# A change to a kernel

A Trainium2 kernel in Tile. Each change is traced through the code before it is run; then its result is given, and at the end why.

## The inputs

From the reference program:

~~~python
D_MODEL = 1024
BATCH = 1
SEQ = 512
DEPTH = 2
GRID_W = 64
CTX_LEN = 256
MIX_WIDTH = D_MODEL
RET_WIDTH = MIX_WIDTH // 2
POOL_WIDTH = MIX_WIDTH - RET_WIDTH
RET_HEADS = 4
RET_HEAD_DIM = RET_WIDTH // RET_HEADS
RET_CHUNK = 128
POOL_WINDOWS = (2, 4, 8, 16)
POOL_GROUPS = len(POOL_WINDOWS)
POOL_GROUP_DIM = POOL_WIDTH // POOL_GROUPS
IN_PROJ_WIDTH = 4 * RET_WIDTH + POOL_WIDTH
IN_PROJ_SPLITS = (RET_WIDTH, 2 * RET_WIDTH, 3 * RET_WIDTH, 4 * RET_WIDTH)
N_GROUPS = 4
EXPERTS_PER_GROUP = 8
N_EXPERTS = N_GROUPS * EXPERTS_PER_GROUP
TOP_K = 2
EXPERT_FF = D_MODEL // 2
MOE_BLOCK = 128
ROPE_BASE = 10000.0
NORM_EPS = 1e-6
kernel_name = "hybrid_retention_pool_hmoe_dit"
_drawn_inputs = setup_inputs
def setup_inputs(seed: int = 0) -> dict:
    key = jax.random.key(seed)
    ks = jax.random.split(key, 24)
    f32 = jnp.float32
    def nrm(k, shape, scale):
        return jax.random.normal(k, shape, f32) * scale
    gamma0 = 1.0 - 2.0 ** (-5.0 - np.arange(RET_HEADS, dtype=np.float32))
    logit0 = jnp.asarray(np.log(gamma0 / (1.0 - gamma0)), f32)
    return {
        "x": nrm(ks[0], (BATCH, SEQ, D_MODEL), 1.0),
        "c": nrm(ks[1], (BATCH, D_MODEL), 1.0),
        "ctx": nrm(ks[2], (BATCH, CTX_LEN, D_MODEL), 1.0),
        "c_ctx": nrm(ks[3], (D_MODEL,), 1.0),
        "ada_w": nrm(ks[4], (DEPTH, D_MODEL, 6 * D_MODEL), 0.5 * D_MODEL ** -0.5),
        "ada_b": nrm(ks[5], (DEPTH, 6 * D_MODEL), 0.02),
        "norm1_g": 1.0 + nrm(ks[6], (DEPTH, D_MODEL), 0.1),
        "w_in": nrm(ks[7], (DEPTH, D_MODEL, IN_PROJ_WIDTH), D_MODEL ** -0.5),
        "decay_fwd": logit0[None, :] + nrm(ks[8], (DEPTH, RET_HEADS), 0.05),
        "decay_bwd": logit0[None, :] + nrm(ks[9], (DEPTH, RET_HEADS), 0.05),
        "pool_w": nrm(ks[10], (DEPTH, POOL_GROUPS, POOL_GROUP_DIM, POOL_GROUP_DIM), POOL_GROUP_DIM ** -0.5),
        "pool_scale": 1.0 + nrm(ks[11], (DEPTH, POOL_WIDTH), 0.1),
        "w_out": nrm(ks[12], (DEPTH, MIX_WIDTH, D_MODEL), MIX_WIDTH ** -0.5),
        "norm2_g": 1.0 + nrm(ks[13], (DEPTH, D_MODEL), 0.1),
        "router_g_w": nrm(ks[14], (DEPTH, D_MODEL, N_GROUPS), D_MODEL ** -0.5),
        "router_g_b": nrm(ks[15], (DEPTH, N_GROUPS), 0.01),
        "router_e_w": nrm(ks[16], (DEPTH, D_MODEL, N_EXPERTS), D_MODEL ** -0.5),
        "router_e_b": nrm(ks[17], (DEPTH, N_EXPERTS), 0.01),
        "exp_w_gate": nrm(ks[18], (DEPTH, N_EXPERTS, D_MODEL, EXPERT_FF), D_MODEL ** -0.5),
        "exp_w_up": nrm(ks[19], (DEPTH, N_EXPERTS, D_MODEL, EXPERT_FF), D_MODEL ** -0.5),
        "exp_w_down": nrm(ks[20], (DEPTH, N_EXPERTS, EXPERT_FF, D_MODEL), EXPERT_FF ** -0.5),
        "final_norm_g": 1.0 + nrm(ks[21], (D_MODEL,), 0.1),
    }
def setup_inputs(seed=0):
    import zlib
    import numpy as np
    out = dict(_drawn_inputs(seed))
    spreads = {}
    factors = {'router_g_b': 32.017, 'router_e_b': 6.64}
    for name, (base, spread) in spreads.items():
        noise = np.random.default_rng([zlib.crc32(name.encode()), seed]).standard_normal(out[name].shape)
        drawn = base * np.exp(spread * noise) if base else spread * noise
        out[name] = __import__('jax').numpy.asarray(drawn.astype(out[name].dtype))
    for name, factor in factors.items():
        out[name] = (out[name] * factor).astype(out[name].dtype)
    return out
~~~

## The kernel

This version passes the check below. Parts that the changes do not touch are left out, as marked.

~~~python
import math
from contextlib import ExitStack
import concourse.bass as bass
import concourse.tile as tile
from concourse import mybir
from concourse._compat import with_exitstack
F32 = mybir.dt.float32
F16 = mybir.dt.float16
BF16 = mybir.dt.bfloat16
I32 = mybir.dt.int32
AF = mybir.ActivationFunctionType
ALU = mybir.AluOpType
AX = mybir.AxisListType
ET = mybir.EngineType
D = 1024
NLAT = 512
NCTX = 256
DEPTH = 2
H = 4
KC = 8
NE = 32
FF = 512
CAP = 96
WS = 64.0
IWS = 1.0 / WS
VS = 1024.0
EPS = 1e-6
KSC = 128.0 ** -0.5
# ... lines 29 to 35 stand in the diff
    pc = ctx.enter_context(tc.tile_pool(name="const", bufs=1))
    pg = ctx.enter_context(tc.tile_pool(name="g", bufs=NG))
    prw = ctx.enter_context(tc.tile_pool(name="r", bufs=NR))
    pw = ctx.enter_context(tc.tile_pool(name="w", bufs=10))
    ps_ = ctx.enter_context(tc.tile_pool(name="s", bufs=4))
    pp = ctx.enter_context(tc.tile_pool(name="p", bufs=8, space=bass.MemoryType.PSUM))
    pd = ctx.enter_context(tc.tile_pool(name="d", bufs=1, space=bass.MemoryType.DRAM))
    ctx.enter_context(tc.manual_schedule())
    def G(shape, dt, name):
        return pg.tile(shape, dt, name=name, tag="G")
    def R(shape, dt, name):
        return prw.tile(shape, dt, name=name, tag="R")
    def W(shape, dt, name="wt"):
        return pw.tile(shape, dt, name=name, tag="W")
    def S(shape, dt=F32, name="st"):
        return ps_.tile(shape, dt, name=name, tag="S")
    def P(shape, name="pt"):
        return pp.tile(shape, F32, name=name, tag="P")
    V, A, Q, T = nc.vector, nc.scalar, nc.gpsimd, nc.tensor
    modr = [pd.tile([4, 2, D], F32, name=f"modr{l}") for l in range(DEPTH)]
# ... lines 56 to 61 stand in the diff
        return ("win", l, g, hf), a["w_in"][l, g, hf * 512:(hf + 1) * 512, :].rearrange(
            "(c p) f -> p c f", p=128), [128, 4, 512]
    def wout_item(l, n, hf):
        return ("wout", l, n, hf), a["w_out"][l, hf * 512:(hf + 1) * 512, n * 512:(n + 1) * 512].rearrange(
            "(c p) f -> p c f", p=128), [128, 4, 512]
    def exp_item(l, e, m, hf):
        if m < 2:
            src = a[("exp_w_gate", "exp_w_up")[m]][l, e, hf * 512:(hf + 1) * 512, :].rearrange(
                "(c p) f -> p c f", p=128)
            return ("exp", l, e, m, hf), src, [128, 4, 512]
        src = a["exp_w_down"][l, e, hf * 256:(hf + 1) * 256, :].rearrange("(c p) f -> p c f", p=128)
# ... lines 73 to 86 stand in the diff
                items.append(win_item(l, MATS[mi + 1], sub))
            if mi == 4 and sub >= 2:
                items.append(wout_item(l, 0, sub - 2))
            items += [ada_item(*q) for q in ada_plan[l][n]]
        items += [wout_item(l, 1, 0), wout_item(l, 1, 1)]
        ex = [exp_item(l, e, m, hf) for e in range(NE) for m in range(3) for hf in range(2)]
        items += ex[:2]
# ... lines 94 to 96 left out
    st = {"nl": 0, "ng": 0, "depth": 4}
    raws = {}
    def pump():
        while st["nl"] < len(items) and st["nl"] - st["ng"] < st["depth"]:
            key, src, shape = items[st["nl"]]
            t = R(shape, F32, "raw")
            nc.sync.dma_start(out=t, in_=src)
            raws[key] = t
            st["nl"] += 1
    def get(*key):
        assert items[st["ng"]][0] == key, (items[st["ng"]][0], key)
        if key not in raws:
            st["depth"] = max(st["depth"], 1)
            pump()
        t = raws.pop(key)
# ... lines 112 to 133 stand in the diff
        nonlocal o_
        r = cf[:, o_:o_ + n]
        o_ += n
        return r
    ident = cslice(128)
    edge = cslice(64).rearrange("p (g e) -> p g e", g=4)
    iot = cslice(128)
# ... lines 141 to 146 stand in the diff
    cosT = cslice(512)
# ... lines 148 to 154 stand in the diff
    dec = par[:, 656:672]
    V.memset(sel, 0.0)
    A.activation(sel[:, :, 0:2], cv, AF.Silu)
    ones_c = pc.tile([128, 1], F32, name="ones_c")
    V.memset(ones_c, 1.0 / 128.0)
    mhalf = pc.tile([128, 8], F32, name="mhalf")
    V.memset(mhalf, -0.5)
    ones16 = pc.tile([128, 128], F16, name="ones16")
    V.memset(ones16, 1.0)
    tri16 = pc.tile([128, 128], F16, name="tri16")
    dpos = pc.tile([128, 128], F32, name="dpos")
    dneg = pc.tile([128, 128], F32, name="dneg")
    V.tensor_scalar(tri16, dtab, 0.0, None, op0=ALU.is_gt)
# ... lines 168 to 236 stand in the diff
        return t
    def rms(xin, i):
        sq = W([128, D], BF16, "sqj")
        ss = S([128, 1], F32, "ss")
        A.activation(sq, xin, AF.Square, accum_out=ss)
        V.tensor_scalar(ss, ss, 1.0 / D, EPS, op0=ALU.mult, op1=ALU.add)
        Q.tensor_tensor(ss, ss, mhalf[:, 0:1], op=ALU.pow)
        return ss
    def conv_half(t, hi, lo):
        A.activation(hi, t, AF.Copy, scale=WS)
        V.scalar_tensor_tensor(lo, t, WS, hi, op0=ALU.mult, op1=ALU.subtract)
    convs = {}
    def conv_w(kind, l, g, hf):
        if hf == 0:
            convs[kind, l, g] = (G([128, KC, 512], F16, "whi"), G([128, KC, 512], F16, "wlo"))
        hi, lo = convs[kind, l, g]
        t = get(kind, l, g, hf)
        conv_half(t, hi[:, 4 * hf:4 * hf + 4, :], lo[:, 4 * hf:4 * hf + 4, :])
        pump()
    def mm3(o, lh, ll, rh, rl, first, last):
        T.matmul(o, lhsT=lh, rhs=rh, start=first, stop=False)
        T.matmul(o, lhsT=lh, rhs=rl, start=False, stop=False)
        T.matmul(o, lhsT=ll, rhs=rh, start=False, stop=last)
    def split(hi, lo, src, eng=None):
# ... lines 261 to 279 stand in the diff
    def mod_flush(keep=0):
        while len(mod_pend) > keep:
            lo, tmp, hi, eng = mod_pend.pop(0)
            eng.tensor_tensor(lo, tmp, hi, op=ALU.subtract)
    def modulate(l, hT, src, v, c, in_sbuf):
        hTh, hTl, hTc = hT
        n = 512 if v == 0 else 256
        sc = abT[l][:, 8 + c, v:v + 1]
        sh = abT[l][:, c, v:v + 1]
        hi = hTh[:, c, :] if v == 0 else hTc[:, 0, c, :]
        lo = hTl[:, c, :] if v == 0 else hTc[:, 1, c, :]
        if in_sbuf:
            V.tensor_scalar(src, src, sc, sh, op0=ALU.mult, op1=ALU.add)
            A.activation(hi, src, AF.Copy)
            tmp = src
        else:
            tmp = W([128, 512], F32, "hmod")[:, :n]
            V.tensor_scalar(tmp, src, sc, sh, op0=ALU.mult, op1=ALU.add)
# ... lines 298 to 313 stand in the diff
            xx = xtiles[i // 2][:, i % 2, :]
            ss = rms(xx, i0 + i)
            V.tensor_scalar(xx, xx, ss, None, op0=ALU.mult)
    def proj_T(hT, wt, col, do_ctx=True, do_lat=True):
        hTh, hTl, hTc = hT
        hi, lo = wt
        sl = slice(col * 128, (col + 1) * 128)
        pl = pcx = None
        if do_lat:
            pl = P([128, 512], "pjl")
            for c in range(KC):
                mm3(pl, hi[:, c, sl], lo[:, c, sl], hTh[:, c, :], hTl[:, c, :], c == 0, c == KC - 1)
        if do_ctx:
            pcx = P([128, 512], "pjc")[:, 0:256]
# ... lines 328 to 333 stand in the diff
        sl = slice(256, 384)
        for t0, nt in ((0, 4), (4, 2)):
            pv = P([128, 4, 128], "pjv")
            for i in range(nt):
                for c in range(KC):
                    if t0 == 0:
# ... lines 340 to 368 left out
        A.activation(qf, iot, AF.Exp, scale=lg[:, kf:kf + 1], bias=lg[:, kf:kf + 1])
        A.activation(qb, iot, AF.Exp, scale=nlg[:, kb:kb + 1], bias=lg128[:, kb:kb + 1])
        V.tensor_tensor(dm, dm, ident, op=ALU.add)
# ... lines 372 to 376 left out
        for t0, nt in ((0, 4), (4, 2)):
# ... lines 378 to 389 left out
        for dst, k_, t in ((pA[:, 0], f, 4), (pA[:, 1], b, 5), (pA[:, 2], f, 5), (pA[:, 3], b, 4),
                           (pB[:, 0], f, 0), (pC[:, 0], b, 3), (pB[:, 1], f, 1), (pC[:, 1], b, 2),
                           (pB[:, 2], f, 2), (pC[:, 2], b, 1)):
            T.matmul(dst, lhsT=k_[:, t, :], rhs=vt[:, t, :], start=True, stop=True)
        V.tensor_copy(sg_[:, 0:2], pA[:, 0:2])
        add = [(pA[:, 2], pA[:, 3])] + [(pB[:, i], pC[:, i]) for i in range(3)]
        for k_, (af, ab) in enumerate(add):
# ... lines 397 to 404 left out
        for t0, nt in job["segs"]:
# ... lines 406 to 412 left out
        for d, t0, nt in ((0, 0, 4), (1, 0, 4), (0, 5, 1), (1, 4, 1)):
# ... lines 414 to 419 left out
        vt, gt, rt1, sg_ = job["vt"], job["gt"], job["rt1"], job["st"]
        job["sq"], job["og"] = [], []
        for (t0, nt), sw in zip(job["segs"], job["sw"]):
# ... lines 423 to 444 left out
        for (t0, nt), sq in zip(job["segs"], job["sq"]):
# ... lines 446 to 448 left out
        nt = sum(n for _, n in job["segs"])
# ... lines 450 to 455 left out
        for (t0, nt), og in zip(job["segs"], job["og"]):
# ... lines 457 to 465 left out
        nt = 808 if pcx is not None else 528
# ... lines 467 to 476 left out
        for o, n, src, _ in streams:
# ... lines 478 to 488 left out
        for o, n, _, t0 in streams:
# ... lines 490 to 497 left out
    def pool_mm(pf, mix, pwt):
        l, g, cur, streams = pf
        for o, n, _, t0 in streams:
            pq = P([128, 512], "pq")
            T.matmul(pq[:, :n], lhsT=pwt[:, g, :], rhs=cur[:, o:o + n], start=True, stop=True)
            tmp = W([128, 512], F32, "pqs")
# ... lines 504 to 510 stand in the diff
        nc.scalar.dma_start(out=pwt, in_=a["pool_w"][l].rearrange("g c d -> c g d"))
        steps = iter(range(20))
        def sub_work():
            n = next(steps)
            mi, sub = divmod(n, 4)
            if sub < 2 and mi < 4:
                conv_w("win", l, MATS[mi + 1], sub)
            if mi == 4 and sub >= 2:
                conv_w("wout", l, 0, sub - 2)
# ... lines 520 to 532 stand in the diff
            wt = convs.pop(("win", l, h))
            qkt = G([128, 2, 768], F32, "qk")
            vgt = G([128, 2, 768], F32, "vg")
            qt, kt = qkt[:, 0, :], qkt[:, 1, :]
            vt, gt = r3(vgt[:, 0, :]), vgt[:, 1, :]
            prev = job
            job = dict(l=l, h=h, qt=qt, kt=kt, vt=vt, gt=gt, mix=mix, segs=segs, ctx_out=ctx_out)
            pl, pcx = proj_T(hT, wt, 1)
# ... lines 541 to 549 stand in the diff
                ret_mean(prev)
# ... lines 551 to 560 stand in the diff
            ret_scores(job)
# ... lines 562 to 567 stand in the diff
    def out_and_route(l, mix, job, nt):
        mh, ml, mc = mix
        nv = 2 if nt > 4 else 1
        wts = [convs.pop(("wout", l, 0))]
        rt = Route(l, nt)
        h2 = []
        rows = []
# ... lines 575 to 577 left out
        XS = {}
        def y_mm(i, n, chunks, last):
            hi, lo = wts[n]
            if (i, n) not in pys:
                pys[i, n] = [P([128, 512], "py"), 0]
            pyt, k = pys[i, n]
            for c in chunks:
                if i < 4:
                    ah, al = mh[:, c, i * 128:(i + 1) * 128], ml[:, c, i * 128:(i + 1) * 128]
                else:
                    ah, al = (mc[:, q, c, (i - 4) * 128:(i - 3) * 128] for q in range(2))
                k += 1
                mm3(pyt, ah, al, hi[:, c, :], lo[:, c, :], k == 1, k == KC)
            pys[i, n][1] = k
        def load_x(j):
# ... lines 593 to 606 stand in the diff
            xx = XS[i // 2][:, i % 2, :]
            ss = rms(xx, i)
            nc.scalar.dma_start(out=xs[l][i * 128:(i + 1) * 128, :], in_=xx)
            ht = h2[i // 2]
            hs = []
# ... lines 612 to 619 stand in the diff
        def rt_tr(i):
            h2f = h2f_t.pop(i)
            hbs = []
            for q in range(2):
                pt = P([128, 4, 128], "h2p")
                for m in range(4):
                    c = 4 * q + m
                    T.transpose(pt[:, m, :], h2f[q][:, m * 128:(m + 1) * 128], ident)
                hb = W([128, 512], F32, "h2T")
                (A.copy if q else V.tensor_copy)(hb, pt.rearrange("p m n -> p (m n)"))
                hbs.append(hb)
            hb_t[i] = hbs
        def rt_mm(i):
            hbs = hb_t.pop(i)
            pr = P([128, 512], "prl")
            for c in range(KC):
# ... lines 636 to 676 stand in the diff
            ada_columns()
        rt_tr(nt - 1)
        rt_mm(nt - 1)
        return h2, rt
    class Route:
        def __init__(self, l, nt):
            self.nt = nt
            self.tmp = G([128, nt, 220], F32, "rtmp")
# ... lines 685 to 690 left out
        def batch(self, i0, i1):
            nt = i1 - i0
            tmp = self.tmp[:, i0:i1]
# ... lines 694 to 814 left out
        hi, lo = w
# ... lines 816 to 822 left out
        A.activation(sg, pg_, AF.Silu, scale=IWS)
        return sg
    def act_up(pu, sg):
        V.scalar_tensor_tensor(sg, pu, IWS, sg, op0=ALU.mult, op1=ALU.mult)
        at = W([128, 2, 4, CAP], F16, "at")
# ... lines 828 to 831 left out
        hi, lo = w
# ... lines 833 to 838 left out
    def gate_rows(yg, sv, g2r, nv):
# ... lines 840 to 842 left out
        for n in range(2):
            sl = slice(n * 512, (n + 1) * 512)
            gn = yg[0:CAP, 1, sl]
# ... lines 846 to 860 left out
    def conv_e(l, e, m, hf):
        if hf == 0:
            shp = [128, KC, 512] if m < 2 else [128, 4, 1024]
            convs[l, e, m] = (G(shp, F16, "whi"), G(shp, F16, "wlo"))
        hi, lo = convs[l, e, m]
        t = get("exp", l, e, m, hf)
# ... lines 867 to 873 stand in the diff
        def prep(e):
            pe = W([128, nt, CAP], F16, "pe")
            make_sel(pe, posm[:, :, e:e + 1], nt)
            pes[e] = pe
        def front_x(e):
            return gather(h2, pes[e], nt)
        def front_v(e):
            pe = pes.pop(e)
# ... lines 882 to 895 left out
        for e in range(NE):
# ... lines 897 to 901 left out
            yg = G([128, 2, D], F32, "ye")
            if sv is not None:
                gs = gate_rows(yg, sv, g2r, nv)
            pgt = P([128, 4, CAP], "pgate")
            gate_up(convs.pop((l, e, 0)), xe, pgt)
            sg = act_gate(pgt)
# ... lines 908 to 916 stand in the diff
            if sv is None:
                sv, si = front_v(e)
                rt.overflow()
                gs = gate_rows(yg, sv, g2r, nv)
            if nx:
# ... lines 922 to 927 stand in the diff
                sv, si = front_v(e + 1)
                conv_e(l, e + 1, 2, 0)
                conv_e(l, e + 1, 2, 1)
        _, vals = nc.values_load_multi_w_load_instructions(
            rt.novi[0:1, 0:1], engines=mybir.ALL_ENGINES, min_val=0, max_val=16)
        nov = vals[0]
        bc = pc.tile([128, 6], F32, name=f"bc{l}")
        eix = pc.tile([1, 1], I32, name=f"eix{l}")
        V.memset(bc[:, 0:1], -1.0)
        with tc.If(nov > 0):
            with tc.For_i(0, nov) as _i:
# ... lines 939 to 969 left out
                for m in range(3):
                    shp = [128, KC, 512] if m < 2 else [128, 4, 1024]
                    hi, lo = G(shp, F16, "whi"), G(shp, F16, "wlo")
                    nm = ("exp_w_gate", "exp_w_up", "exp_w_down")[m]
                    rr, k_ = (512, 4) if m < 2 else (256, 2)
                    for hf in range(2):
                        raw = rawb.rearrange("p (c n) -> p c n", c=k_)
# ... lines 977 to 986 left out
                yg = G([128, 2, D], F32, "ye")
                gs = gate_rows(yg, sv, g2r, nv)
                down(ws[2], at, sv, yg[:, 0, :])
                scatter(l, yg, si, gs, V)
    rev32 = pc.tile([128, 32], F32, name="rev32")
# ... lines 992 to 1014 stand in the diff
    for j in range(3):
        t = G([128, 2, D], F32, "x")
        for i2 in range(2):
            i = 2 * j + i2
            (nc.scalar if i2 else nc.sync).dma_start(out=t[:, i2, :], in_=xs[0][i * 128:(i + 1) * 128, :])
# ... lines 1020 to 1040 stand in the diff
    ident = np.eye(128, dtype=f)
    inv = (f(10000.0) ** (-np.arange(32, dtype=f) / f(32))).astype(f)
    t = np.arange(512)
    rows, cols = (t // 64).astype(f), (t % 64).astype(f)
    blk, j = p // 32, p % 32
    pos = np.where((blk < 2)[:, None], rows[None, :], cols[None, :]).astype(f)
    ang = (pos * inv[j][:, None]).astype(f)
    cos, sin = np.cos(ang).astype(f), np.sin(ang).astype(f)
    sin = sin * np.where(blk % 2 == 0, f(-1), f(1))[:, None]
    edge = np.ones((4, 16), f)
    for g, w in enumerate(WINS):
        h = w // 2
        for i in range(h):
            edge[g, i] = f(w) / f(h + i)
        for i in range(1, h):
            edge[g, 16 - i] = f(w) / f(h + i)
    edge = np.broadcast_to(edge.reshape(1, 64), (128, 64))
    iot = np.broadcast_to(np.arange(128, dtype=f)[None], (128, 128))
    iot32 = np.broadcast_to(np.arange(32, dtype=f)[None], (128, 32))
# ... lines 1060 to 1091 stand in the diff
    psc = g["pool_scale"].reshape(DEPTH, 4, 128).transpose(2, 0, 1).reshape(128, 8)
    dec = np.stack([g["decay_fwd"], g["decay_bwd"]], axis=1).reshape(1, 16)
    o["par"] = np.ascontiguousarray(np.concatenate(
        [rw, np.broadcast_to(rb, (128, 72)), psc, np.broadcast_to(dec, (128, 16))], axis=1))
    o["fng"] = g["final_norm_g"]
# ... lines 1097 to 1111 left out
~~~

## The check

Each version is built for the chip and then run in the instruction-level simulator with its race detector on. The run must end, and the outputs must be finite and agree with the reference within bounds. A version can fail by a data race, a semaphore race, a deadlock, NaN or inf, wrong values, a read of memory that it has not written, or a refusal by the build. The simulator fills memory that was never written with NaN and refuses most reads of bytes that still belong to an earlier tile. Tile gives a tile its slot at its first write; tiles of one tag take their slots in the order in which the code first writes them, while other ready work may be reordered; a deadlock over slots is found when the kernel is built.

## Change 1, to the kernel above

~~~diff
--- before.py
+++ after.py
@@ -29,7 +29,7 @@
 WINS = (2, 4, 8, 16)
 NG = 14
 NR = 7
-CF0 = 491
+CF0 = 503
 @with_exitstack
 def kernel_body(ctx: ExitStack, tc: tile.TileContext, a: dict, out: bass.AP):
     nc = tc.nc
@@ -56,6 +56,8 @@
     xs = [pd.tile([6 * 128, D], F32, name=f"xs{l}") for l in range(DEPTH)]
     items = []
     def ada_item(l, s, c):
+        if s == 0:
+            return ("ada", l, s, c), a["ada0"][l, c], [128, 2, 2, 512]
         return ("ada", l, s, c), a["ada_w"][l, :, s * 2048:(s + 1) * 2048].rearrange(
             "(p c) f -> p c f", c=KC)[:, c, :], [128, 2048]
     def win_item(l, g, hf):
@@ -73,14 +75,18 @@
         return ("exp", l, e, m, hf), src, [128, 2, 1024]
     MATS = [4, 0, 1, 2, 3]
     ak = [(0, s, c) for s in (1, 2) for c in range(KC)]
+    ak += [(1, 0, c) for c in range(KC)]
     ada_plan = [[[ak.pop(0)] if ak else [] for _ in range(20)]]
-    ada_gap = [(1, 0, c) for c in range(KC)]
+    ada_gap = ak
     ak = [(1, s, c) for s in (1, 2) for c in range(KC)]
     ada_pre = [ak.pop(0) for _ in range(4)]
     ada_plan.append([[ak.pop(0)] if ak else [] for _ in range(20)])
     for l in range(DEPTH):
-        items += [win_item(l, 4, 0), win_item(l, 4, 1)]
-        items += [ada_item(*q) for q in ([(0, 0, c) for c in range(KC)], ada_pre)[l]]
+        if l:
+            items += [win_item(l, 4, 0), win_item(l, 4, 1)] + [ada_item(*q) for q in ada_pre]
+        else:
+            for hf in range(2):
+                items += [win_item(0, 4, hf)] + [ada_item(0, 0, 4 * hf + c) for c in range(4)]
         for n in range(20):
             mi, sub = divmod(n, 4)
             if sub < 2 and mi < 4:
@@ -112,22 +118,22 @@
         st["ng"] += 1
         return t
     cf = pc.tile([128, a["cf"].shape[1]], F32, name="cf")
-    cv = pc.tile([128, KC, 2], F32, name="cv")
+    cvt = pc.tile([128, 64], F32, name="cv")
+    cv = cvt[:, 0:16].rearrange("p (c v) -> p c v", v=2)
+    adac = cvt[:, 16:64].rearrange("p (l k c) -> p l k c", l=2, k=3)
     sel = pc.tile([128, KC, 32], F32, name="sel")
     x_src = a["x"][0]
     c_src = a["ctx"][0]
     def x_tile_src(i):
         return x_src[i * 128:(i + 1) * 128, :] if i < 4 else c_src[(i - 4) * 128:(i - 3) * 128, :]
-    nc.sync.dma_start(out=cv, in_=a["cvec"])
+    nc.sync.dma_start(out=cvt, in_=a["cvec"])
     xt = []
-    for j in range(3):
+    for j in range(2):
         t = G([128, 2, D], F32, "x")
-        for i2 in range(2):
-            (nc.sync if i2 else nc.scalar).dma_start(out=t[:, i2, :], in_=x_tile_src(2 * j + i2))
+        nc.sync.dma_start(out=t, in_=x_src[j * 256:(j + 1) * 256, :].rearrange("(t p) d -> p t d", p=128))
         xt.append(t)
-        if j == 0:
-            nc.scalar.dma_start(out=cf[:, 0:CF0], in_=a["cf"][:, 0:CF0])
-    st["depth"] = NR
+    nc.sync.dma_start(out=cf[:, 0:CF0], in_=a["cf"][:, 0:CF0])
+    st["depth"] = 5
     pump()
     o_ = 0
     def cslice(n):
@@ -141,6 +147,7 @@
     iot32 = cslice(32)
     tokv = cslice(6)
     oneadd = cslice(3)
+    colsel = cslice(12)
     pcol = cslice(2)
     dtab = cslice(128)
     assert o_ == CF0
@@ -148,7 +155,6 @@
     sinT = cslice(512)
     assert o_ == a["cf"].shape[1]
     par = pc.tile([128, a["par"].shape[1]], F32, name="par")
-    nc.scalar.dma_start(out=par, in_=a["par"])
     rw = par[:, 0:2 * KC * 36].rearrange("p (l c n) -> p l c n", l=2, c=KC)
     rb = par[:, 576:576 + 72].rearrange("p (l n) -> p l n", l=2)
     psc = par[:, 648:656].rearrange("p (l g) -> p l g", l=2)
@@ -168,69 +174,89 @@
     V.tensor_scalar(dpos, dtab, 0.0, None, op0=ALU.max)
     V.tensor_scalar(dneg, dtab, -1.0, 0.0, op0=ALU.mult, op1=ALU.max)
     lg = pc.tile([128, 16], F32, name="lg")
-    lgx = pc.tile([128, 4, 16], F32, name="lgx")
-    u, z, z2, acc = (lgx[:, i, :] for i in range(4))
-    V.tensor_scalar(u, dec, -1.0, None, op0=ALU.mult)
-    V.tensor_tensor(u, u, dec, op=ALU.max)
-    A.activation(u, u, AF.Exp, scale=-1.0)
-    V.tensor_scalar(z, u, 2.0, None, op0=ALU.add)
-    V.reciprocal(z, z)
-    V.tensor_tensor(z, z, u, op=ALU.mult)
-    V.tensor_tensor(z2, z, z, op=ALU.mult)
-    V.memset(acc, 1.0 / 19.0)
-    for n in range(17, 0, -2):
-        V.tensor_tensor(acc, acc, z2, op=ALU.mult)
-        V.tensor_scalar(acc, acc, 1.0 / n, None, op0=ALU.add)
-    V.tensor_tensor(acc, acc, z, op=ALU.mult)
-    V.tensor_scalar(lg, dec, 0.0, None, op0=ALU.min)
-    V.scalar_tensor_tensor(lg, acc, -2.0, lg, op0=ALU.mult, op1=ALU.add)
     nlg = pc.tile([128, 16], F32, name="nlg")
-    V.tensor_scalar(nlg, lg, -1.0, None, op0=ALU.mult)
     lg128 = pc.tile([128, 16], F32, name="lg128")
-    V.tensor_scalar(lg128, lg, 128.0, None, op0=ALU.mult)
     cdec = pc.tile([128, 16], F32, name="cdec")
-    A.activation(cdec, lg128, AF.Exp)
     kdec = pc.tile([128, 16], F32, name="kdec")
-    for j in range(4):
-        V.tensor_scalar(kdec[:, 4 * j:4 * j + 4], lg[:, 4 * j:4 * j + 4], pcol[:, j % 2:j % 2 + 1], None, op0=ALU.mult)
-    A.activation(kdec, kdec, AF.Exp)
+    def decay_tables():
+        lgx = pc.tile([128, 4, 16], F32, name="lgx")
+        u, z, z2, acc = (lgx[:, i, :] for i in range(4))
+        V.tensor_scalar(u, dec, -1.0, None, op0=ALU.mult)
+        V.tensor_tensor(u, u, dec, op=ALU.max)
+        A.activation(u, u, AF.Exp, scale=-1.0)
+        V.tensor_scalar(z, u, 2.0, None, op0=ALU.add)
+        V.reciprocal(z, z)
+        V.tensor_tensor(z, z, u, op=ALU.mult)
+        V.tensor_tensor(z2, z, z, op=ALU.mult)
+        V.memset(acc, 1.0 / 19.0)
+        for n in range(17, 0, -2):
+            V.tensor_tensor(acc, acc, z2, op=ALU.mult)
+            V.tensor_scalar(acc, acc, 1.0 / n, None, op0=ALU.add)
+        V.tensor_tensor(acc, acc, z, op=ALU.mult)
+        V.tensor_scalar(lg, dec, 0.0, None, op0=ALU.min)
+        V.scalar_tensor_tensor(lg, acc, -2.0, lg, op0=ALU.mult, op1=ALU.add)
+        V.tensor_scalar(nlg, lg, -1.0, None, op0=ALU.mult)
+        V.tensor_scalar(lg128, lg, 128.0, None, op0=ALU.mult)
+        A.activation(cdec, lg128, AF.Exp)
+        for j in range(4):
+            V.tensor_scalar(kdec[:, 4 * j:4 * j + 4], lg[:, 4 * j:4 * j + 4], pcol[:, j % 2:j % 2 + 1], None, op0=ALU.mult)
+        A.activation(kdec, kdec, AF.Exp)
     abT = [pc.tile([128, 16, 2], F32, name=f"abT{l}") for l in range(DEPTH)]
     adaps = {}
     ada_late = []
+    adabg = {}
+    def ada_begin(l, s):
+        bt = W([128, 512], F32, "adab")
+        nc.sync.dma_start(out=bt, in_=a["adab"][l, s - 1])
+        gt = W([128, 512], F32, "adag")
+        nc.sync.dma_start(out=gt, in_=a["gm"][l, s - 1])
+        adabg[l, s] = (bt, gt)
     def ada_chunk(l, s, c):
-        if c == 0:
-            bt = W([128, 512], F32, "adab")
-            nc.sync.dma_start(out=bt, in_=a["adab"][l, s])
-            gt = W([128, 512], F32, "adag")
-            nc.sync.dma_start(out=gt, in_=a["gm"][l, s])
-            adaps[l, s] = (P([128, 512], "adap"), bt, gt)
+        hf = c // 4
+        first, last = (c % 4 == 0, c % 4 == 3) if s == 0 else (c == 0, c == KC - 1)
+        if first:
+            adaps[l, s] = P([128, 512], "adap")
+        if s and c == KC - 2:
+            ada_begin(l, s)
+        pt = adaps[l, s]
         raw = get("ada", l, s, c)
-        pt, bt, gt = adaps[l, s]
         for j in range(4):
-            T.matmul(pt[32 * j:32 * j + 32, :], lhsT=sel[:, c, :], rhs=raw[:, j * 512:(j + 1) * 512],
-                     start=(c == 0), stop=(c == KC - 1))
+            if s == 0:
+                lhs, rhs = sel[:, 2 * (c % 4) + j // 2, :], raw[:, j // 2, j % 2, :]
+            else:
+                lhs, rhs = sel[:, c, :], raw[:, j * 512:(j + 1) * 512]
+            T.matmul(pt[32 * j:32 * j + 32, :], lhsT=lhs, rhs=rhs, start=first, stop=last)
         pump()
-        if c < KC - 1:
+        if not last:
             return
         del adaps[l, s]
+        if s == 0:
+            bt = W([128, 512], F32, "adab")
+            V.tensor_copy(bt, pt)
+            ada_late.append((l, hf, bt))
+            return
+        bt, gt = adabg.pop((l, s))
         V.tensor_tensor(bt, pt, bt, op=ALU.add)
         V.scalar_tensor_tensor(bt, bt, oneadd[:, s:s + 1], gt, op0=ALU.add, op1=ALU.mult)
-        if s == 0:
-            ada_late.append((l, bt))
-        else:
-            for j in range(4):
-                sec = 2 * (s - 1) + j // 2
-                nc.sync.dma_start(out=modr[l][sec, :, (j % 2) * 512:(j % 2 + 1) * 512],
-                                  in_=bt[32 * j:32 * j + 2, :])
+        for j in range(4):
+            sec = 2 * (s - 1) + j // 2
+            nc.sync.dma_start(out=modr[l][sec, :, (j % 2) * 512:(j % 2 + 1) * 512],
+                              in_=bt[32 * j:32 * j + 2, :])
     def ada_columns():
         while ada_late:
-            l, bt = ada_late.pop()
-            for j in range(4):
-                tp = P([128, 4, 32], "abp")
-                for m in range(4):
-                    T.transpose(tp[:, m, :], bt[32 * j:32 * j + 32, m * 128:(m + 1) * 128],
-                                ident[32 * j:32 * j + 32, 32 * j:32 * j + 32])
-                V.tensor_copy(abT[l][:, 4 * j:4 * j + 4, :], tp[:, :, 0:2])
+            l, hf, bt = ada_late.pop(0)
+            tp = P([128, 2, 4, 2], "abp")
+            for m in range(4):
+                T.matmul(tp[:, :, m, :], lhsT=bt[:, m * 128:(m + 1) * 128], rhs=colsel[:, 0:4],
+                         start=True, stop=True)
+            ab = abT[l].rearrange("p (s h m) v -> p s h m v", s=2, h=2)
+            for sec in range(2):
+                o = ab[:, sec, hf]
+                V.tensor_tensor(o, tp[:, sec], adac[:, l, sec, 4 * hf:4 * hf + 4].unsqueeze(2).to_broadcast([128, 4, 2]),
+                                op=ALU.add)
+                if sec:
+                    V.scalar_tensor_tensor(o, o, 1.0, adac[:, l, 2, 4 * hf:4 * hf + 4].unsqueeze(2).to_broadcast(
+                        [128, 4, 2]), op0=ALU.add, op1=ALU.mult)
     def mod_rows(l, sec, nv=2, tmp_=True):
         t = (R if tmp_ else G)([128, nv, D], F32, "modrow")
         nc.scalar.dma_start(out=t, in_=modr[l][sec, 0:nv].unsqueeze(0).to_broadcast([128, nv, D]))
@@ -261,19 +287,14 @@
         A.activation(hi, src, AF.Copy)
         (eng or V).tensor_tensor(lo, src, hi, op=ALU.subtract)
     SEGS = ((0, 0, 4), (1, 4, 2))
-    def x_transpose(xtiles, v):
-        _, t0, nt = SEGS[v]
-        tt = [G([128, 4, 512], F32, "xTl") for _ in range(2)] if v == 0 else [G([128, KC, 256], F32, "xTc")]
-        outs = {}
-        for c in range(KC):
+    def x_transpose(xtiles, v, chunks, dst):
+        nt = SEGS[v][2]
+        for c in chunks:
             pt = P([128, 512], "xT")
             for i in range(nt):
                 T.transpose(pt[:, i * 128:(i + 1) * 128],
-                            xtiles[(t0 + i) // 2][:, (t0 + i) % 2, c * 128:(c + 1) * 128], ident)
-            dst = tt[c // 4][:, c % 4, :] if v == 0 else tt[0][:, c, :]
-            A.copy(dst, pt[:, :nt * 128])
-            outs[v, c] = dst
-        return outs
+                            xtiles[i // 2][:, i % 2, c * 128:(c + 1) * 128], ident)
+            A.copy(dst[c // 4][:, c % 4, :nt * 128] if v == 0 else dst[0][:, c, :], pt[:, :nt * 128])
     def alloc_hT():
         return (G([128, KC, 512], F16, "hTh"), G([128, KC, 512], F16, "hTl"), G([128, 2, KC, 256], F16, "hTc"))
     mod_pend = []
@@ -298,16 +319,17 @@
             A.activation(hi, src, AF.Identity, scale=sc, bias=sh)
         mod_pend.append((lo, tmp, hi, Q if c % 2 else V))
         mod_flush(2)
-    def x_transpose_mod(l, xtiles, hT):
-        for v, t0, nt in SEGS:
-            for c0 in (0, 4):
-                pts = [P([128, 512], "xT") for _ in range(4)]
-                for i in range(nt):
-                    for c in range(c0, c0 + 4):
-                        T.transpose(pts[c - c0][:, i * 128:(i + 1) * 128],
-                                    xtiles[(t0 + i) // 2][:, (t0 + i) % 2, c * 128:(c + 1) * 128], ident)
-                for c in range(c0, c0 + 4):
-                    modulate(l, hT, pts[c - c0][:, :nt * 128], v, c, False)
+    def x_transpose_mod(l, xtiles, hT, v):
+        nt = SEGS[v][2]
+        gs_ = 4 if v == 0 else 2
+        for c0 in range(0, KC, gs_):
+            pts = [P([128, 512], "xT") for _ in range(gs_)]
+            for i in range(nt):
+                for c in range(c0, c0 + gs_):
+                    T.transpose(pts[c - c0][:, i * 128:(i + 1) * 128],
+                                xtiles[i // 2][:, i % 2, c * 128:(c + 1) * 128], ident)
+            for c in range(c0, c0 + gs_):
+                modulate(l, hT, pts[c - c0][:, :nt * 128], v, c, False)
         mod_flush()
     def norm_in_place(xtiles, i0=0):
         for i in range(2 * len(xtiles)):
@@ -328,6 +350,12 @@
             for c in range(KC):
                 mm3(pcx, hi[:, c, sl], lo[:, c, sl], hTc[:, 0, c, :], hTc[:, 1, c, :], c == 0, c == KC - 1)
         return pl, pcx
+    def pool_lat(hT, wt, pls, chunks):
+        hi, lo = wt
+        for c in chunks:
+            for g in range(4):
+                sl = slice(g * 128, (g + 1) * 128)
+                mm3(pls[g], hi[:, c, sl], lo[:, c, sl], hT[0][:, c, :], hT[1][:, c, :], c == 0, c == KC - 1)
     def proj_v(hT, wt, vt):
         hTh, hTl, hTc = hT
         hi, lo = wt
@@ -504,7 +532,7 @@
             V.tensor_scalar(tmp[:, :n], pq[:, :n], psc[:, l, g:g + 1], None, op0=ALU.mult)
             hi, lo = mix_dst(mix, 4 + g, t0, n)
             split(hi, lo, tmp[:, :n], Q)
-    def mixer(l, hT, ctx_out):
+    def mixer(l, hT, ctx_out, pls):
         mix = (G([128, KC, 512], F16, "mixh"), G([128, KC, 512], F16, "mixl"),
                G([128, 2, KC, 256], F16, "mixc") if ctx_out else None)
         pwt = W([128, 4, 128], F32, "pwt")
@@ -520,13 +548,26 @@
             for q in ada_plan[l][n]:
                 ada_chunk(*q)
         wt = convs.pop(("win", l, 4))
-        back = None
+        backs = []
+        fronts = [lambda pcx, g=g: backs.append(pool_front(l, g, pls[g], pcx)) for g in range(4)]
+        pcs = [None] * 4
         for g in range(4):
-            pl, pcx = proj_T(hT, wt, g, do_ctx=ctx_out)
-            if back:
-                pool_mm(back, mix, pwt)
-            back = pool_front(l, g, pl, pcx)
+            if ctx_out:
+                pcs[g] = proj_T(hT, wt, g, do_lat=False)[1]
+            if g == 2:
+                if ctx_out:
+                    pool_mm(backs.pop(0), mix, pwt)
+                    fronts[2](pcs[2])
+            elif g < 2:
+                fronts[g](pcs[g])
             sub_work()
+        def pool_step(h, sub):
+            if h == 0:
+                if backs:
+                    pool_mm(backs.pop(0), mix, pwt)
+                k = sub + (3 if ctx_out else 2)
+                if k < 4:
+                    fronts[k](pcs[k])
         segs = ((0, 4), (4, 2)) if ctx_out else ((0, 4),)
         job = None
         for h in range(H):
@@ -541,9 +582,7 @@
             if prev:
                 ret_o(prev)
             rope_out(pl, pcx, kt, IWS * KSC)
-            if back:
-                pool_mm(back, mix, pwt)
-                back = None
+            pool_step(h, 0)
             sub_work()
             pl, pcx = proj_T(hT, wt, 0, do_ctx=ctx_out)
             if prev:
@@ -551,10 +590,12 @@
             rope_out(pl, pcx, qt, IWS)
             ret_k(job)
             job["dtb"] = ret_tables(l, h)
+            pool_step(h, 1)
             sub_work()
             proj_v(hT, wt, vt)
             if prev:
                 ret_out(prev)
+            pool_step(h, 2)
             sub_work()
             pl, pcx = proj_T(hT, wt, 3, do_ctx=ctx_out)
             ret_kv(job)
@@ -562,6 +603,7 @@
             A.activation(gt[:, 0:512], pl, AF.Silu, scale=IWS)
             if ctx_out:
                 A.activation(gt[:, 512:768], pcx, AF.Silu, scale=IWS)
+            pool_step(h, 3)
             ada_columns()
             sub_work()
         return mix, job
@@ -593,14 +635,14 @@
             xx = G([128, 2, D], F32, "xr")
             src = (x_src, c_src)[j // 2][(j % 2) * 256:(j % 2) * 256 + 256, :] if l == 0 else \
                 xs[0][j * 256:(j + 1) * 256, :]
-            nc.scalar.dma_start(out=xx, in_=src.rearrange("(t p) d -> p t d", p=128))
+            nc.sync.dma_start(out=xx, in_=src.rearrange("(t p) d -> p t d", p=128))
             XS[j] = xx
         def resid(i, n, eng):
             v = 0 if i < 4 else 1
             pyt = pys.pop((i, n))[0]
             xx = XS[i // 2][:, i % 2, :]
             tmp = W([128, 512], F32, "ytmp")
-            V.tensor_tensor(tmp, pyt, rows[0][:, v, n * 512:(n + 1) * 512], op=ALU.mult)
+            V.tensor_tensor(tmp, pyt, rows[v][0][:, n * 512:(n + 1) * 512], op=ALU.mult)
             eng.tensor_tensor(xx[:, n * 512:(n + 1) * 512], xx[:, n * 512:(n + 1) * 512], tmp, op=ALU.add)
         def norm2(i):
             v = 0 if i < 4 else 1
@@ -612,8 +654,8 @@
             for n in range(2):
                 sl = slice(n * 512, (n + 1) * 512)
                 hf_ = W([128, 512], F32, "h2f")
-                V.scalar_tensor_tensor(hf_, xx[:, sl], ss, rows[2][:, v, sl], op0=ALU.mult, op1=ALU.mult)
-                V.tensor_tensor(hf_, hf_, rows[1][:, v, sl], op=ALU.add)
+                V.scalar_tensor_tensor(hf_, xx[:, sl], ss, rows[v][2][:, sl], op0=ALU.mult, op1=ALU.mult)
+                V.tensor_tensor(hf_, hf_, rows[v][1][:, sl], op=ALU.add)
                 split(ht[:, 0, i % 2, sl], ht[:, 1, i % 2, sl], hf_, Q)
                 hs.append(hf_)
             h2f_t[i] = hs
@@ -636,41 +678,54 @@
                 T.matmul(pr[:, 0:36], lhsT=hbs[c // 4][:, (c % 4) * 128:(c % 4 + 1) * 128], rhs=rw[:, l, c, :],
                          start=(c == 0), stop=(c == KC - 1))
             V.tensor_tensor(rt.L[:, i, :], pr[:, 0:36], rb[:, l, :], op=ALU.add)
+        def load_rows(v):
+            g1 = R([128, D], F32, "modrow")
+            t = R([128, 2, D], F32, "modrow")
+            nc.scalar.dma_start(out=g1, in_=modr[l][0, v].unsqueeze(0).to_broadcast([128, D]))
+            nc.scalar.dma_start(out=t, in_=modr[l][1:3, v].unsqueeze(0).to_broadcast([128, 2, D]))
+            rows.append((g1, t[:, 0], t[:, 1]))
         first = [4, 5, 6, 7, 0, 1, 2]
-        rows.append(mod_rows(l, 0, nv))
-        for j in range(nt // 2):
-            load_x(j)
         ret_o(job)
+        load_rows(0)
+        load_x(0)
+        conv_w("wout", l, 1, 0)
         y_mm(0, 0, first, False)
         ret_mean(job)
         ada_columns()
-        conv_w("wout", l, 1, 0)
+        conv_w("wout", l, 1, 1)
+        load_x(1)
+        wts.append(convs.pop(("wout", l, 1)))
         y_mm(1, 0, first, False)
         ret_out(job)
-        conv_w("wout", l, 1, 1)
-        wts.append(convs.pop(("wout", l, 1)))
-        y_mm(2, 0, first, False)
-        rows.append(mod_rows(l, 1, nv))
-        rows.append(mod_rows(l, 2, nv))
-        h2 += [G([128, 2, 2, D], F16, f"h2_{j}") for j in range(nt // 2)]
-        for i in range(nt):
-            y_mm(i, 0, [3] if i < 3 else range(KC), True)
-            resid(i, 0, Q)
-        conv_e(l, 0, 0, 0)
-        conv_e(l, 0, 0, 1)
+        y_mm(0, 1, first, False)
+        st["depth"] = NR - 2
         for i in range(nt):
             lastt = i == nt - 1
-            y_mm(i, 1, range(KC), True)
-            if i >= 2:
-                rt_mm(i - 2)
+            if i % 2 == 0:
+                h2.append(G([128, 2, 2, D], F16, f"h2_{i // 2}"))
+            y_mm(i, 0, [3] if i < 2 else range(KC), True)
             if lastt:
                 rt.batch(0, nt - 2)
+            resid(i, 0, Q)
+            if i == 2:
+                conv_e(l, 0, 0, 0)
+                conv_e(l, 0, 0, 1)
+            half = 0 if i == 0 else 4
+            if half:
+                y_mm(i, 1, range(half), False)
+                rt_tr(i - 1)
+            y_mm(i, 1, range(half, KC) if i else [3], True)
             resid(i, 1, V if lastt else Q)
-            if i >= 1:
-                rt_tr(i - 1)
+            if i:
+                rt_mm(i - 1)
             norm2(i)
-        rt_mm(nt - 2)
+            if i % 2 and nt > i + 3:
+                load_x(i // 2 + 2)
+            if i == 3 and nt > 4:
+                load_rows(1)
+        st["depth"] = NR
         rt.positions()
+        pump()
         if l == 0:
             for q in ada_gap:
                 ada_chunk(*q)
@@ -867,7 +922,7 @@
         k_ = 4 if m < 2 else 2
         conv_half(t, hi[:, k_ * hf:k_ * hf + k_, :], lo[:, k_ * hf:k_ * hf + k_, :])
         pump()
-    def moe(l, h2, rt, nt):
+    def moe(l, h2, rt, nt, post_load=None):
         nv = 2 if nt > 4 else 1
         posm, v4 = rt.posm, rt.v4
         pes = {}
@@ -908,9 +963,6 @@
             if nx:
                 conv_e(l, e + 1, 0, 0)
                 conv_e(l, e + 1, 0, 1)
-            elif l == 0:
-                conv_w("win", 1, 4, 0)
-                conv_w("win", 1, 4, 1)
             put = P([128, 4, CAP], "pup")
             gate_up(convs.pop((l, e, 1)), xe, put)
             at = act_up(put, sg)
@@ -922,6 +974,11 @@
                 conv_e(l, e + 1, 1, 0)
                 xe = front_x(e + 1)
                 conv_e(l, e + 1, 1, 1)
+            elif l == 0:
+                conv_w("win", 1, 4, 0)
+                conv_w("win", 1, 4, 1)
+            else:
+                post_load()
             down(convs.pop((l, e, 2)), at, sv, yg[:, 0, :])
             scatter(l, yg, si, gs, Q if nx else V)
             if nx:
@@ -992,23 +1049,40 @@
     V.tensor_scalar(rev32, iot32, -1.0, 32.0, op0=ALU.mult, op1=ALU.add)
     iot1 = pc.tile([128, CAP], F16, name="iot1")
     V.tensor_scalar(iot1, iot[:, 0:CAP], 1.0, None, op0=ALU.add)
+    xc = G([128, 2, D], F32, "x")
+    nc.sync.dma_start(out=xc, in_=c_src.rearrange("(t p) d -> p t d", p=128))
+    st["depth"] = NR
+    pump()
+    norm_in_place(xt)
+    xT = [G([128, 4, 512], F32, "xTl") for _ in range(2)]
+    x_transpose(xt, 0, range(4), xT)
     conv_w("win", 0, 4, 0)
-    norm_in_place(xt[0:2], 0)
-    conv_w("win", 0, 4, 1)
-    xT = x_transpose(xt, 0)
-    norm_in_place(xt[2:3], 4)
+    x_transpose(xt, 0, range(4, KC), xT)
+    hT = alloc_hT()
+    wt = convs["win", 0, 4]
+    pls = [P([128, 512], "pjl") for _ in range(4)]
+    for hf in range(2):
+        for c in range(4 * hf, 4 * hf + 4):
+            ada_chunk(0, 0, c)
+        ada_columns()
+        for c in range(4 * hf, 4 * hf + 4):
+            modulate(0, hT, xT[hf][:, c % 4, :], 0, c, True)
+        mod_flush()
+        pool_lat(hT, wt, pls, range(4 * hf, 4 * hf + 4))
+        if hf == 0:
+            conv_w("win", 0, 4, 1)
+            norm_in_place([xc], 4)
+            xTc = G([128, KC, 256], F32, "xTc")
+            x_transpose([xc], 1, range(KC), [xTc])
+        else:
+            nc.sync.dma_start(out=par, in_=a["par"])
+            nc.sync.dma_start(out=cf[:, CF0:], in_=a["cf"][:, CF0:])
     for c in range(KC):
-        ada_chunk(0, 0, c)
-    xT.update(x_transpose(xt, 1))
-    ada_columns()
-    nc.scalar.dma_start(out=cf[:, CF0:], in_=a["cf"][:, CF0:])
-    hT = alloc_hT()
-    for v in range(2):
-        for c in range(KC):
-            modulate(0, hT, xT[v, c], v, c, True)
+        modulate(0, hT, xTc[:, c, :], 1, c, True)
     mod_flush()
+    decay_tables()
     st["depth"] = 4
-    mix, job = mixer(0, hT, True)
+    mix, job = mixer(0, hT, True, pls)
     h2, rt = out_and_route(0, mix, job, 6)
     moe(0, h2, rt, 6)
     xt = []
@@ -1020,21 +1094,30 @@
         xt.append(t)
     for q in ada_pre:
         ada_chunk(*q)
-    norm_in_place(xt)
+    norm_in_place(xt[:2])
     hT = alloc_hT()
-    x_transpose_mod(1, xt, hT)
+    x_transpose_mod(1, xt[:2], hT, 0)
+    norm_in_place(xt[2:], 4)
+    pls = [P([128, 512], "pjl") for _ in range(4)]
+    pool_lat(hT, convs["win", 1, 4], pls, range(KC))
+    x_transpose_mod(1, xt[2:], hT, 1)
     st["depth"] = 4
-    mix, job = mixer(1, hT, False)
+    mix, job = mixer(1, hT, False, pls)
     h2, rt = out_and_route(1, mix, job, 4)
-    moe(1, h2, rt, 4)
-    fg = G([128, D], F32, "fg")
-    nc.scalar.dma_start(out=fg, in_=a["fng"].unsqueeze(0).to_broadcast([128, D]))
+    fg = []
+    def load_fg():
+        fg.append(G([128, D], F32, "fg"))
+        nc.scalar.dma_start(out=fg[0], in_=a["fng"].unsqueeze(0).to_broadcast([128, D]))
+    moe(1, h2, rt, 4, load_fg)
+    xf = []
     for i in range(4):
         xx = G([128, D], F32, "xf")
-        (nc.sync if i % 2 else nc.scalar).dma_start(out=xx, in_=xs[1][i * 128:(i + 1) * 128, :])
+        (nc.scalar if i % 2 else nc.sync).dma_start(out=xx, in_=xs[1][i * 128:(i + 1) * 128, :])
+        xf.append(xx)
+    for i, xx in enumerate(xf):
         ss = rms(xx, i)
-        V.scalar_tensor_tensor(xx, xx, ss, fg, op0=ALU.mult, op1=ALU.mult)
-        (nc.sync if i % 2 else nc.scalar).dma_start(out=out[0, i * 128:(i + 1) * 128, :], in_=xx)
+        V.scalar_tensor_tensor(xx, xx, ss, fg[0], op0=ALU.mult, op1=ALU.mult)
+        nc.sync.dma_start(out=out[0, i * 128:(i + 1) * 128, :], in_=xx)
 def _constants(np):
     f = np.float32
     p = np.arange(128)
@@ -1060,32 +1143,39 @@
     tokv = (np.arange(6)[None, :] * 128 + p[:, None] + 1).astype(f)
     oneadd = np.zeros((128, 3), f)
     q = p // 32
-    oneadd[:, 0] = (q >= 2)
+    colsel = np.zeros((128, 12), f)
+    for r in range(4):
+        for v in range(2):
+            colsel[32 * r + v, 2 * (r % 2) + v] = 1
     oneadd[:, 2] = (q < 2)
     pcol = np.stack([127 - p, p], axis=1).astype(f)
     dt = (np.arange(128)[None, :] - p[:, None]).astype(f)
-    return np.concatenate([ident, edge, iot, iot32, tokv, oneadd, pcol, dt, cos, sin], axis=1).astype(f)
+    return np.concatenate([ident, edge, iot, iot32, tokv, oneadd, colsel, pcol, dt, cos, sin], axis=1).astype(f)
 def _arrays(inputs):
     import numpy as np
     g = {k: np.ascontiguousarray(v) for k, v in inputs.items()}
     f = np.float32
     o = {n: g[n] for n in ("x", "ctx", "ada_w", "pool_w", "w_out", "exp_w_gate", "exp_w_up", "exp_w_down")}
     o["cf"] = _constants(np)
-    o["cvec"] = np.ascontiguousarray(
-        np.stack([g["c"].reshape(128, KC), g["c_ctx"].reshape(128, KC)], axis=2))
+    b0 = g["ada_b"][:, 0:2048].reshape(DEPTH, 2, KC, 128)
+    gn = g["norm1_g"].reshape(DEPTH, 1, KC, 128)
+    adac = np.concatenate([b0, gn], axis=1).transpose(3, 0, 1, 2).reshape(128, 48)
+    cs = np.stack([g["c"].reshape(128, KC), g["c_ctx"].reshape(128, KC)], axis=2).reshape(128, 16)
+    o["cvec"] = np.ascontiguousarray(np.concatenate([cs, adac], axis=1))
     w = g["w_in"].reshape(DEPTH, D, 5, 4, 128)
     heads = w[:, :, 0:4].transpose(0, 3, 1, 2, 4).reshape(DEPTH, 4, D, 512)
     pool = w[:, :, 4].reshape(DEPTH, 1, D, 512)
     o["w_in"] = np.ascontiguousarray(np.concatenate([heads, pool], axis=1))
     b = g["ada_b"].reshape(DEPTH, 3, 4, 1, 512)
-    adab = np.zeros((DEPTH, 3, 4, 32, 512), f)
-    adab[:, :, :, 0:2] = b
-    o["adab"] = adab.reshape(DEPTH, 3, 128, 512)
-    gm = np.ones((DEPTH, 3, 4, 32, 512), f)
-    gm[:, 0, 2:4] = g["norm1_g"].reshape(DEPTH, 2, 1, 512)
-    gm[:, 2, 0:2] = g["norm2_g"].reshape(DEPTH, 2, 1, 512)
-    gm[:, 1, 0:2] = f(IWS)
-    o["gm"] = gm.reshape(DEPTH, 3, 128, 512)
+    adab = np.zeros((DEPTH, 2, 4, 32, 512), f)
+    gm = np.ones((DEPTH, 2, 4, 32, 512), f)
+    adab[:, :, :, 0:2] = b[:, 1:3]
+    gm[:, 1, 0:2] = g["norm2_g"].reshape(DEPTH, 2, 1, 512)
+    gm[:, 0, 0:2] = f(IWS)
+    a0 = g["ada_w"][:, :, 0:2048].reshape(DEPTH, 128, 4, 2, 2, 2, 512)
+    o["ada0"] = np.ascontiguousarray(a0.transpose(0, 5, 2, 1, 3, 4, 6)).reshape(DEPTH, KC, 128, 2, 2, 512)
+    o["adab"] = adab.reshape(DEPTH, 2, 128, 512)
+    o["gm"] = gm.reshape(DEPTH, 2, 128, 512)
     rw = np.concatenate([g["router_g_w"], g["router_e_w"]], axis=2)
     rw = rw.reshape(DEPTH, KC, 128, 36).transpose(2, 0, 1, 3).reshape(128, -1)
     rb = np.concatenate([g["router_g_b"], g["router_e_b"]], axis=1).reshape(1, 72)
~~~

### Trace

1. The diff in order.
- `CF0` 491 to 503, with a new `colsel` of 12 columns.
- `ada_item` for s=0 reads a new array `ada0`, as [128,2,2,512].
- The `items` order, `ada_plan` and `ada_gap` change.
- `cv` becomes `cvt` with `adac`; x loads become two latent tiles plus a later `xc`; `par` loads later.
- The decay tables move into `decay_tables()`.
- `ada_chunk` and `ada_columns` are rewritten (tags P and W).
- `x_transpose`, `x_transpose_mod` and `pool_lat` change; `pls` holds four P tiles.
- The mixer defers the pool fronts.
- `out_and_route` is re-ordered, with `load_rows` (tag R) and new depths.
- `moe` gains `post_load`; the host arrays are re-laid.

2. Does the `get` order match `items`? For layer 0, `items` hold win(0,4,0), ada c=0..3, win(0,4,1), ada c=4..7. The code calls `conv_w("win",0,4,0)`, then at hf=0 chunks 0..3 and `conv_w(...,1)`, then chunks 4..7, which matches. `ak` holds 16+8=24 entries; 20 are popped into the plan, and `ada_gap = ak` keeps (1,0,4..7) before `ak` is rebound. Chunks (1,0,0..3) run at n=16..19. In `out_and_route` the gets are wout 1/0, wout 1/1, exp 0/0/0, exp 0/0/1, then the gap. That is the order printed up to `ex[:2]`; lines 94-96, which place the gap, are left out and unchanged. At e=31 the win conversions move after the last `exp` get, still in sequence, so the assert holds.

3. Is the ada arithmetic right? `a0` splits the row as p*8+2a+b and the column as (s, h, 512). The transpose gives chunk 4h+a with [p, b, s, 512]. The matmul takes `sel[:, 2*(c%4)+j//2]` with `raw[:, j//2, j%2]`, so b=j//2 and s=j%2. For c=0, j=3 this is row p*8+1, section 1. `start` is at c%4==0 and `stop` at c%4==3. Partials for b=0 and b=1 lie at 32j. `colsel[32r+v, 2*(r%2)+v]=1` sums r=0,2 into section 0 and r=1,3 into section 1. `tp[f,s,m,v]` is then feature hf*512+m*128+f, and `abT` column 8s+4h+m fits. Bias and gain come from `adac[p,l,k,c]`, laid out by `transpose(3,0,1,2)`. Section 1 gives (1+scale)*g, as `modulate` reads.

4. Are unwritten values read there? `V.memset(sel, 0.0)` zeroes the other 30 columns, so every partition of `pt` is written before `V.tensor_copy(bt, pt)`. Each `tp` matmul is a lone group with start; per the Trainium skill's PSUM page, start clears bits and not data, so the four column sets of one bank survive. The output AP is [128,2,2] strided against a moving operand of 4 columns: the counts agree, though no printed line shows the builder's shape rule. That remains a small residual.

5. Constants: 128+64+128+32+6+3+12+2+128=503, and `cslice` takes `colsel` between `oneadd` and `pcol`, as the concat does. `adab` and `gm` shrink to s=1,2 and are indexed `s - 1`; norm2 sits at [:,1,0:2] and IWS at [:,0,0:2]. Consistent.

6. Is `par` read too early? `dec` is read only inside `decay_tables()`, called after `nc.sync.dma_start(out=par...)`. `rw`, `rb` and `psc` are used in the mixer and later. `cf[:, CF0:]` is loaded in hf=1, before `rope_out`. Tile orders each load against its readers.

7. PSUM slots (8). Prefix: four `pls`, plus adap, abp or transpose tiles that drain at once. Layer 0, g=3: pls[3], pcs[3] and adap live, then pl and pcx make 5, and `pool_step(0,0)` adds pq before `fronts[3]` frees two. Layer 1: adap spans `ada_pre`, with four `pts` making 5; then four `pls` and two `pts` make 7. All below 8.

8. Pool steps. Layer 0: fronts 0, 1, 2 with mm 0 at g=2; then h=0 does mm 1, front 3, mm 2, mm 3. Layer 1: fronts 0, 1, then mm 0, front 2, mm 1, front 3, mm 2, mm 3. All four run once. Two results now wait at once where one did. Their tag is in left-out lines; if it is W, the old bt and gt, formerly held through all eight chunks, are now taken only at c=6 (n=6, after mm 3 in layer 0), which offsets it. If it is G, the sum cannot be formed.

9. G slots (14) in `out_and_route`, nt=6. Just before `conv_e` at i=2: mix 3, wout 4, xr1, xr2, h2_0, rtmp = 11 (xr0 is released after `norm2(1)`). `conv_e` makes 13, and h2_1 in `norm2(2)` makes 14. At i=4 h2_2 needs a slot; xr1 is released after `norm2(3)`, and mixh and mixl after the last `y_mm` of i=3, so 12. It fits, with nothing to spare at h2_1.

10. R slots (7). `load_rows(0)` takes 2 beside depth 4, then `NR - 2` = 5, sum 7. `load_rows(1)` comes after `norm2(3)`, the last reader of rows 0, so two slots free before two are asked for. Depth returns to 7 and `pump()` runs after the last `norm2`, when rows 1 also free. No cycle.

11. Router order. At i, `rt_tr(i-1)` and `rt_mm(i-1)`; at i=5 `batch(0,4)` has rows 0..3 from i=1..4. `rt_mm(4)` follows in the loop, and tile 5 after it. `y_mm` chunks: 7+[3] for (0,0), (1,0) and (0,1); 4+4 for the rest; 8 each, so stop falls on k=8. `load_x(2)` runs at i=1 only for nt=6, and `rows[1]` exists before i=4.

12. Accumulation in `pool_lat`: start c=0, stop c=7, four own banks, `hi` chunk c<4 written by `conv_w` hf 0 before use and the rest by hf 1. `hTc` is written before `mixer`. `load_fg` holds one G slot at the last expert of layer 1, where `h2` has two tiles rather than three and no win pair waits, so there is room.

13. Weighing. Arithmetic, orders and the countable slots close. The riskiest new access is `h2_1` at the full G pool, closed by the release of xr0 after its store in `norm2(1)`. The doubled pool results in hidden lines and the strided matmul output remain the doubts, a slot deadlock being likeliest if it fails. The forecast is a pass.

Verdict before the run: it passes the check (chance of passing: 73 in 100).

### Result

The version passed the check.

## Why change 1 passed

A near version deadlocked:

~~~text
DeadlockException: Deadlock detected!
Tile pgx_16380 (needed by I-16317, BassTileConditionalBlock from kernel.py::987) is waiting for a slot of tag 'P' of pool 'p' (bufs=8); only 1 of that tag's slots is held (by adap_16244), but this control-flow block can't start until as many are free as its body uses.
If the tiles on a line above must be live at the same time, raise bufs= for their tag or give some of them another tag.
  line 1195, in kernel: with tile.TileContext(nc) as tc:
~~~

From that version to this one (the hunks that bear on the fault; 13 others are left out):

~~~diff
--- before.py
+++ after.py
@@ -85,6 +84,5 @@
     for l in range(DEPTH):
         if l:
-            items += [ada_item(*q) for q in ada_pre[:2]]
-            items += [win_item(l, 4, 0), win_item(l, 4, 1)] + [ada_item(*q) for q in ada_pre[2:]]
+            items += [win_item(l, 4, 0), win_item(l, 4, 1)] + [ada_item(*q) for q in ada_pre]
         else:
             for hf in range(2):
@@ -967,6 +976,4 @@
                 conv_e(l, e + 1, 1, 1)
             elif l == 0:
-                for q in ada_pre[:2]:
-                    ada_chunk(*q)
                 conv_w("win", 1, 4, 0)
                 conv_w("win", 1, 4, 1)
@@ -1089,5 +1093,5 @@
             (nc.scalar if i2 else nc.sync).dma_start(out=t[:, i2, :], in_=xs[0][i * 128:(i + 1) * 128, :])
         xt.append(t)
-    for q in ada_pre[2:]:
+    for q in ada_pre:
         ada_chunk(*q)
     norm_in_place(xt[:2])
~~~

The place that breaks most easily is the overflow block after the expert loop, `with tc.If(nov > 0):`. The near version's message gives the rule: a control-flow block cannot start until as many slots of a tag are free as its body uses. There, one of the 8 'P' slots was held by `adap_16244`, so the body's `pgx_16380` could never get its slot.

The lines that differ explain the holder. The near version ran `for q in ada_pre[:2]: ada_chunk(*q)` in the `elif l == 0` arm of the last expert. That is chunks (1,1,0) and (1,1,1). `ada_chunk` opens `adaps[l, s] = P([128, 512], "adap")` at c=0 for s=1 and closes it only at c=7. Its later chunks were traced after the block, so the tile stayed live across it.

Here the arm holds only `conv_w("win", 1, 4, 0)` and `conv_w("win", 1, 4, 1)`, which take no P tile. `for q in ada_pre:` runs all four chunks after `moe(0, h2, rt, 6)`. The group run in the gap, (1,0,4..7) in `ada_gap`, starts at c=4, stops at c=7, and is copied out of its P tile there by `V.tensor_copy(bt, pt)`, before `moe`. No adap group is then open at either layer's block.

On a chip. No chip run of this version is shown, and a pass in the simulator leaves that open.

The trace in hindsight. The forecast was right, but no step tested the deciding place. Step 7 counted P slots for the prefix, mixer and layer 1 start, and skipped the conditional block after the experts; step 2 used the moved win conversions only for `get` order. Recounted, one detail is false: step 11 gives 4+4 chunks for the rest, but that holds only for (i,1) with i of 1 or more, while (i,0) with i of 2 or more runs `range(KC)` in one call. Its sum of 8 each stands, so the stop still falls on k=8. The pass settles, for build and simulator, step 4's doubt on `tp[:, :, m, :]` and step 8's on two waiting pool results. Step 8 guessed the hidden tag of those results, step 9's G total rests on left-out allocations of the router and retention, and step 12's room for `fg` ignores the block's G need, whose body is partly left out.

To carry over. When a change moves work ahead of a `tc.If` block whose body uses at least as many tiles of the PSUM tag as its `bufs`, check that no multi-step PSUM accumulation opened before the block is closed only after it, since the block then needs all the tag's slots free at its start.
